# Opening weight-unit load and split, high-part-first pair matmuls, pacing of the SSD decay work, and placement of one weight split before the SSD output loop

A Trainium2 kernel in raw Bass, reviewed for correctness before it was run.

## The reference

~~~python
import math
import jax, jax.numpy as jnp
from jax import lax
import numpy as np
D_MODEL = 1024
BATCH = 1
SEQ = 256
DEPTH = 2
N_MIXERS = 2
N_CONV_LAYERS = (DEPTH + 1) // 2
N_SSD_LAYERS = DEPTH // 2
RMS_EPS = 1e-6
FFN_RESIDUAL_WEIGHT = 0.5
D_FF = 2816
SC_WIDTH = 3
SSD_EXPAND = 2
D_INNER = SSD_EXPAND * D_MODEL
SSD_HEAD_DIM = 64
SSD_HEADS = D_INNER // SSD_HEAD_DIM
SSD_GROUPS = 8
SSD_HPG = SSD_HEADS // SSD_GROUPS
D_STATE = 128
SSD_CONV_WIDTH = 4
SSD_CONV_DIM = D_INNER + 2 * SSD_GROUPS * D_STATE
SSD_IN_DIM = D_INNER + SSD_CONV_DIM + SSD_HEADS
SSD_CHUNK = 128
N_MEM = 256
XA_HEADS = 4
XA_HEAD_DIM = D_MODEL // XA_HEADS
kernel_name = "hybrid_shortconv_ssd_macaron_memxattn"
def _rmsnorm(x, g):
    xf = x.astype(jnp.float32)
    y = xf * lax.rsqrt(jnp.mean(xf * xf, axis=-1, keepdims=True) + RMS_EPS)
    return (y * g.astype(jnp.float32)).astype(x.dtype)
def _swiglu(h, w_gate_up, w_down):
    g, u = jnp.split(h @ w_gate_up, 2, axis=-1)
    return (jax.nn.silu(g) * u) @ w_down
def _causal_depthwise_conv(x, kernel):
    k = kernel.shape[0]
    return lax.conv_general_dilated(
        x, kernel[:, None, :].astype(x.dtype), window_strides=(1,),
        padding=[(k - 1, 0)], dimension_numbers=("NWC", "WIO", "NWC"),
        feature_group_count=x.shape[-1])
def _short_conv_mixer(h, w_in, kernel, w_out):
    b_gate, c_gate, v = jnp.split(h @ w_in, 3, axis=-1)
    return (b_gate * _causal_depthwise_conv(c_gate * v, kernel)) @ w_out
def _segsum_exp(a_cum):
    q = a_cum.shape[-1]
    diff = a_cum[..., :, None] - a_cum[..., None, :]
    mask = jnp.tril(jnp.ones((q, q), dtype=bool))
    return jnp.exp(jnp.where(mask, diff, -jnp.inf))
def _ssd_mixer(h, w_in, conv_kernel, conv_bias, dt_bias, a_log, d_skip, gate_norm, w_out):
    f32 = jnp.float32
    bsz, seq, _ = h.shape
    nc = seq // SSD_CHUNK
    z, xbc, dt = jnp.split(h @ w_in, [D_INNER, D_INNER + SSD_CONV_DIM], axis=-1)
    xbc = jax.nn.silu(_causal_depthwise_conv(xbc, conv_kernel) + conv_bias)
    xs, bm, cm = jnp.split(xbc, [D_INNER, D_INNER + SSD_GROUPS * D_STATE], axis=-1)
    dt = jax.nn.softplus(dt.astype(f32) + dt_bias.astype(f32))
    a = -jnp.exp(a_log.astype(f32))
    da = (dt * a).reshape(bsz, nc, SSD_CHUNK, SSD_GROUPS, SSD_HPG)
    da = da.transpose(0, 3, 4, 1, 2)
    a_cum = jnp.cumsum(da, axis=-1)
    x = xs.astype(f32).reshape(bsz, nc, SSD_CHUNK, SSD_GROUPS, SSD_HPG, SSD_HEAD_DIM)
    xdt = x * dt.reshape(bsz, nc, SSD_CHUNK, SSD_GROUPS, SSD_HPG)[..., None]
    bm = bm.astype(f32).reshape(bsz, nc, SSD_CHUNK, SSD_GROUPS, D_STATE)
    cm = cm.astype(f32).reshape(bsz, nc, SSD_CHUNK, SSD_GROUPS, D_STATE)
    decay = _segsum_exp(a_cum)
    cb = jnp.einsum("bclgn,bcsgn->bgcls", cm, bm)
    y_diag = jnp.einsum("bgcls,bgrcls,bcsgrp->bclgrp", cb, decay, xdt)
    decay_states = jnp.exp(a_cum[..., -1:] - a_cum)
    states = jnp.einsum("bcsgn,bgrcs,bcsgrp->bcgrpn", bm, decay_states, xdt)
    chunk_decay = jnp.exp(a_cum[..., -1])
    def step(prev, inp):
        st, dec = inp
        return prev * dec[..., None, None] + st, prev
    init = jnp.zeros((bsz, SSD_GROUPS, SSD_HPG, SSD_HEAD_DIM, D_STATE), f32)
    _, prev_states = lax.scan(step, init, (jnp.moveaxis(states, 1, 0),
                                           jnp.moveaxis(chunk_decay, -1, 0)))
    y_off = jnp.einsum("bclgn,cbgrpn,bgrcl->bclgrp", cm, prev_states, jnp.exp(a_cum))
    y = y_diag + y_off + x * d_skip.astype(f32).reshape(SSD_GROUPS, SSD_HPG)[:, :, None]
    y = y.reshape(bsz, seq, D_INNER) * jax.nn.silu(z.astype(f32))
    yg = y.reshape(bsz, seq, SSD_GROUPS, D_INNER // SSD_GROUPS)
    yg = yg * lax.rsqrt(jnp.mean(yg * yg, axis=-1, keepdims=True) + RMS_EPS)
    y = yg.reshape(bsz, seq, D_INNER) * gate_norm.astype(f32)
    return y.astype(h.dtype) @ w_out
def _memory_cross_attn(h, mem_n, w_q, w_kv, w_o):
    f32 = jnp.float32
    bsz, seq, _ = h.shape
    q = (h @ w_q).reshape(bsz, seq, XA_HEADS, XA_HEAD_DIM)
    k, v = jnp.split(mem_n @ w_kv, 2, axis=-1)
    k = k.reshape(bsz, N_MEM, XA_HEADS, XA_HEAD_DIM)
    v = v.reshape(bsz, N_MEM, XA_HEADS, XA_HEAD_DIM)
    s = jnp.einsum("bshd,bmhd->bhsm", q.astype(f32), k.astype(f32)) * (XA_HEAD_DIM ** -0.5)
    p = jax.nn.softmax(s, axis=-1)
    o = jnp.einsum("bhsm,bmhd->bshd", p, v.astype(f32)).reshape(bsz, seq, D_MODEL)
    return o.astype(h.dtype) @ w_o
def setup_inputs(seed: int = 0) -> dict:
    key = jax.random.key(seed)
    ks = iter(jax.random.split(key, 32))
    f32 = jnp.float32
    def nrm(shape, fan_in):
        return jax.random.normal(next(ks), shape, f32) * (fan_in ** -0.5)
    def gain(shape):
        return 1.0 + 0.02 * jax.random.normal(next(ks), shape, f32)
    x = jax.random.normal(next(ks), (BATCH, SEQ, D_MODEL), f32)
    mem = jax.random.normal(next(ks), (BATCH, N_MEM, D_MODEL), f32)
    ffn_norm = gain((DEPTH, 2, D_MODEL))
    ffn_w_gate_up = nrm((DEPTH, 2, D_MODEL, 2 * D_FF), D_MODEL)
    ffn_w_down = nrm((DEPTH, 2, D_FF, D_MODEL), D_FF)
    mix_norm = gain((DEPTH, D_MODEL))
    conv_w_in = nrm((N_CONV_LAYERS, D_MODEL, 3 * D_MODEL), D_MODEL)
    conv_kernel = nrm((N_CONV_LAYERS, SC_WIDTH, D_MODEL), SC_WIDTH)
    conv_w_out = nrm((N_CONV_LAYERS, D_MODEL, D_MODEL), D_MODEL)
    ssd_w_in = nrm((N_SSD_LAYERS, D_MODEL, SSD_IN_DIM), D_MODEL)
    ssd_conv_kernel = nrm((N_SSD_LAYERS, SSD_CONV_WIDTH, SSD_CONV_DIM), SSD_CONV_WIDTH)
    ssd_conv_bias = 0.02 * jax.random.normal(next(ks), (N_SSD_LAYERS, SSD_CONV_DIM), f32)
    dt0 = jnp.exp(jax.random.uniform(next(ks), (N_SSD_LAYERS, SSD_HEADS), f32)
                  * (math.log(0.1) - math.log(0.001)) + math.log(0.001))
    dt0 = jnp.maximum(dt0, 1e-4)
    ssd_dt_bias = dt0 + jnp.log(-jnp.expm1(-dt0))
    ssd_a_log = jnp.log(jax.random.uniform(next(ks), (N_SSD_LAYERS, SSD_HEADS), f32, 1.0, 16.0))
    ssd_d_skip = gain((N_SSD_LAYERS, SSD_HEADS))
    ssd_gate_norm = gain((N_SSD_LAYERS, D_INNER))
    ssd_w_out = nrm((N_SSD_LAYERS, D_INNER, D_MODEL), D_INNER)
    xa_norm = gain((DEPTH, D_MODEL))
    xa_mem_norm = gain((DEPTH, D_MODEL))
    xa_w_q = nrm((DEPTH, D_MODEL, D_MODEL), D_MODEL)
    xa_w_kv = nrm((DEPTH, D_MODEL, 2 * D_MODEL), D_MODEL)
    xa_w_o = nrm((DEPTH, D_MODEL, D_MODEL), D_MODEL)
    final_norm = gain((D_MODEL,))
    return {
        "x": x, "mem": mem,
        "ffn_norm": ffn_norm, "ffn_w_gate_up": ffn_w_gate_up, "ffn_w_down": ffn_w_down,
        "mix_norm": mix_norm,
        "conv_w_in": conv_w_in, "conv_kernel": conv_kernel, "conv_w_out": conv_w_out,
        "ssd_w_in": ssd_w_in, "ssd_conv_kernel": ssd_conv_kernel, "ssd_conv_bias": ssd_conv_bias,
        "ssd_dt_bias": ssd_dt_bias, "ssd_a_log": ssd_a_log, "ssd_d_skip": ssd_d_skip,
        "ssd_gate_norm": ssd_gate_norm, "ssd_w_out": ssd_w_out,
        "xa_norm": xa_norm, "xa_mem_norm": xa_mem_norm, "xa_w_q": xa_w_q,
        "xa_w_kv": xa_w_kv, "xa_w_o": xa_w_o,
        "final_norm": final_norm,
    }
def reference(x, mem, ffn_norm, ffn_w_gate_up, ffn_w_down, mix_norm,
              conv_w_in, conv_kernel, conv_w_out,
              ssd_w_in, ssd_conv_kernel, ssd_conv_bias, ssd_dt_bias, ssd_a_log,
              ssd_d_skip, ssd_gate_norm, ssd_w_out,
              xa_norm, xa_mem_norm, xa_w_q, xa_w_kv, xa_w_o, final_norm):
    for i in range(DEPTH):
        x = x + FFN_RESIDUAL_WEIGHT * _swiglu(_rmsnorm(x, ffn_norm[i, 0]),
                                              ffn_w_gate_up[i, 0], ffn_w_down[i, 0])
        h = _rmsnorm(x, mix_norm[i])
        j = i // N_MIXERS
        if i % N_MIXERS == 0:
            y = _short_conv_mixer(h, conv_w_in[j], conv_kernel[j], conv_w_out[j])
        else:
            y = _ssd_mixer(h, ssd_w_in[j], ssd_conv_kernel[j], ssd_conv_bias[j],
                           ssd_dt_bias[j], ssd_a_log[j], ssd_d_skip[j],
                           ssd_gate_norm[j], ssd_w_out[j])
        x = x + y
        x = x + _memory_cross_attn(_rmsnorm(x, xa_norm[i]), _rmsnorm(mem, xa_mem_norm[i]),
                                   xa_w_q[i], xa_w_kv[i], xa_w_o[i])
        x = x + FFN_RESIDUAL_WEIGHT * _swiglu(_rmsnorm(x, ffn_norm[i, 1]),
                                              ffn_w_gate_up[i, 1], ffn_w_down[i, 1])
    return _rmsnorm(x, final_norm)
_drawn_inputs = setup_inputs
def setup_inputs(seed=0):
    import zlib
    import numpy as np
    out = dict(_drawn_inputs(seed))
    spreads = {}
    factors = {'ffn_norm': 3.138,
     'ssd_conv_bias': 3.611,
     'ssd_d_skip': 8.0,
     'ssd_gate_norm': 4.805,
     'xa_norm': 8.0,
     'xa_mem_norm': 8.0,
     'final_norm': 2.825}
    for name, (base, spread) in spreads.items():
        noise = np.random.default_rng([zlib.crc32(name.encode()), seed]).standard_normal(out[name].shape)
        drawn = base * np.exp(spread * noise) if base else spread * noise
        out[name] = __import__('jax').numpy.asarray(drawn.astype(out[name].dtype))
    for name, factor in factors.items():
        out[name] = (out[name] * factor).astype(out[name].dtype)
    return out
~~~

## The kernel before

This version passed the check below.

Parts that the change does not touch are left out, as marked.

~~~python
from contextlib import ExitStack
import numpy as np
import concourse.bass as bass
from concourse import mybir
F32 = mybir.dt.float32
F32R = mybir.dt.float32r
ALU = mybir.AluOpType
ACT = mybir.ActivationFunctionType
AX = mybir.AxisListType
P = 128
SEQ = 256
D_MODEL = 1024
KT = D_MODEL // P
D_FF = 2816
FT = D_FF // P
N_MEM = 256
HEADS = 4
HEAD_W = D_MODEL // HEADS
GROUPS = 8
HPG = 4
HD = 64
SSD_HEADS = GROUPS * HPG
CHUNK = 128
D_INNER = SSD_HEADS * HD
IT = D_INNER // P
GW = D_INNER // GROUPS
EPS = 1e-6
UNIT_W = KT * P
DOWN_W = FT // 2 * P
SLOTS = 4
AHEAD = 3
HALF_W = UNIT_W // 2
X_CHUNKS = [(0, 1), (1, 2), (2, 4), (4, 6), (6, 8)]
N_NORMS = 11
C_GAIN = 0
C_EYE = C_GAIN + N_NORMS * KT
C_CONVK = C_EYE + P
C_SSDK = C_CONVK + KT * 3
C_SSDB = C_SSDK + 32 * 4
C_GATE = C_SSDB + 32
C_DTB = C_GATE + IT
C_ALOG = C_DTB + SSD_HEADS
C_DSKIP = C_ALOG + SSD_HEADS
C_TRI = C_DSKIP + SSD_HEADS
C_ALL = C_TRI + P
NORM_MIX0, NORM_XA0, NORM_MIX1, NORM_XA1, NORM_FINAL, NORM_MEM = 1, 2, 5, 6, 8, 9
PHASES = [
# ... lines 48 to 54 left out
LAST_NORM = 8
# ... lines 56 to 65 left out
def trunk(nc, x_t, mem_t, small, w_gu, w_down, w_conv_in, w_conv_out, w_z, w_xbc, w_dt, w_ssd_out,
# ... lines 67 to 71 left out
    with ExitStack() as ctx:
        def sb(name, shape, dt=F32):
            return ctx.enter_context(nc.sbuf_tensor(name, shape, dt))
# ... lines 75 to 79 left out
        def sem(name):
            return ctx.enter_context(nc.semaphore(name))
# ... lines 82 to 124 left out
        mx, neg_mx, tot, inv_tot = (sb(n, [P, 2]) for n in ("mx", "neg_mx", "tot", "inv_tot"))
        act_xbc = [raw[:, s, UNIT_W:UNIT_W + SEQ] for s in range(4)]
        b_nat = [f32_at(f"b_nat{i}", P, at_ + 4 * UNIT_W) for i, at_ in enumerate((w_hi_at[0], w_lo_at[0]))]
        state = f32_at("state", GW, w_hi_at[2] + 4 * UNIT_W)
        xn = sb("xn", [P, 2, GW])
        xd = sb("xd", [P, 2, GW])
# ... lines 131 to 134 left out
        mem_sq, mem_ssq = acc
        var_y, rms_y, sum_y = (sb(n, [P, 2, 2]) for n in ("var_y", "rms_y", "sum_y"))
        rms_n, rms_mem_n, var_n, root_n = (sb(n, [P, 2]) for n in ("rms_n", "rms_mem_n", "var_n", "root_n"))
        root_y = sb("root_y", [P, 2, 2])
        H = SSD_HEADS
        d = {n: sb("dt_" + n, [P, 2, H]) for n in ("sp", "nacum")}
        for i, n in enumerate(("x", "abs", "e", "u", "ln", "c", "inv")):
            c0 = UNIT_W + SEQ + i % 2 * 2 * H
            d[n] = raw[:, i // 2, c0:c0 + 2 * H].rearrange("p (c h) -> p c h", c=2)
        a_exp, e_acum, dsd, rest = (sb(n, [P, H]) for n in ("a_exp", "e_acum", "dsd", "rest"))
        da = corr[1][:, :].rearrange("p (c h) -> p c h", c=2)
        tri = cst[:, C_TRI:C_TRI + P]
        bank = [ctx.enter_context(nc.psum_tensor(f"bank{i}", [P, 512], F32)) for i in range(8)]
        mem_in, gain_in, cst_in = sem("mem_in"), sem("gain_in"), sem("cst_in")
        x_in = {k0: sem(f"x_in{k0}") for k0, _ in X_CHUNKS}
        half_in = [sem(f"half_in{n}") for n in range(2)]
        hi_half, lo_half, eye_in = sem("hi_half"), sem("lo_half"), sem("eye_in")
        landed = [sem(f"landed{s}") for s in range(SLOTS)]
        hi_ready, lo_ready = sem("hi_ready"), sem("lo_ready")
        unit_done = sem("unit_done")
        evac = [sem(f"evac{b}") for b in range(4)]
        corr_ready, t_ready = sem("corr_ready"), sem("t_ready")
        silu_ready = sem("silu_ready")
        ahi_ready, a_ready = sem("ahi_ready"), sem("a_ready")
        x_ready = sem("x_ready")
        hhi_ready, h_ready = sem("hhi_ready"), sem("h_ready")
        sq_ready, ssq_step, mem_step = sem("sq_ready"), sem("ssq_step"), sem("mem_step")
        ss_done, rms_n_ready, spread_done, rms_ready = (sem(n) for n in ("ss_done", "rms_n_ready", "spread_done", "rms_ready"))
        ones_set, pads_set = sem("ones_set"), sem("pads_set")
        dve_step, act_step, pool_step = sem("dve_step"), sem("act_step"), sem("pool_step")
        mem_hi, mem_lo = sem("mem_hi"), sem("mem_lo")
# ... lines 166 to 199 left out
        FFN_A = {0: 0, 1: FT + KT + KT, 2: 2 * FT + 2 * KT, 3: 3 * FT + 3 * KT}
        KV_PARTS = KT + 4
        CONV_SCALED, Q_SCALED = 0, KT - 1
        CONV_A, Q_A = FT, {0: FT + KT, 1: 3 * FT + 2 * KT}
        X_COUNT = {n: KT * i for i, n in enumerate(("down0", "conv_out", "down1", "down2", "down3"))}
        pair_first, pair_count = {}, 0
        for name, units, _ in PHASES:
            if name[:4] == "down" or name[:2] == "gu" or name in ("conv_in", "q0") or name in ("k0", "k1"):
                pair_first[name] = pair_count
                pair_count += KT if name in X_COUNT else units - (name == "conv_in")
# ... lines 210 to 212 left out
        OUT_NORM = {"down0": 1, "conv_out": 2, "o0": 3, "down1": 4, "down2": 5, "ssd_out": 6, "o1": 7, "down3": 8}
        SS_INDEX = {0: 0, "mem": 1, 1: 2, 2: 3, 3: 4, 4: 5, 5: 6, 6: 7, 7: 8, 8: 9}
# ... lines 215 to 218 left out
        LAST_TILE = ("down3", KT - 1)
        def x_signal(phase, k):
            if phase in X_COUNT:
                return x_ready, X_COUNT[phase] + k + 1
            b, use = bank_use(phase, k)
            return evac[b], use + 1
        FINAL_BANKS = ((2, 3), (5, 6))
        OUT_CHUNKS = ((0, 256), (256, 512), (512, 1024))
        def final_source(t, c0, c1):
            return bank[FINAL_BANKS[t][c0 // 512]][:, c0 % 512:c0 % 512 + c1 - c0]
        H_FIRST = [KT * b for b in range(LAST_NORM)]
        H_NORMED = 8
        PAIRS = GROUPS * HPG // 2
        SPREAD_FIRST = 9
        def decays_by(s):
            return min(PAIRS, max(0, 2 * (s - 5)))
        SSD_UNITS = 4 * GROUPS + KT
        SSD_STEPS = SSD_UNITS + 2
        LATE, LAST_ROOT = 5, 7
        TAIL = {"y": {7: 35}, "zs": {7: 36}, "state": {7: 36}, "y_add": {7: 36}, "yo": {6: 34, 7: 36}, "yoff": {6: 35, 7: 37},
                "square": {6: 36, 7: 38}, "root": {6: 37, 7: 38}, "yn": {5: 35, 6: 37, 7: 38}, "yt": {5: 35, 6: 38, 7: 39}, "a_rest": {5: 36, 6: 39, 7: 40}}
        STEADY = {"cb": 4, "xt": 5, "b_nat": 5, "m0": 5, "m1": 6, "xn": 6, "y": 9, "zs": 9, "state": 10, "y_add": 10, "yo": 11,
                  "yoff": 12, "square": 13, "root": 14, "yn": 15, "yt": 16, "a_rest": 17}
        due = {}
        for stage, after in STEADY.items():
            for g in range(GROUPS):
                due[stage, TAIL.get(stage, {}).get(g, 4 * g + after)] = g
        def turn_bank(g):
            return bank[5 if g < GROUPS - 1 else 7]
        def value_bank(h):
            return bank[7 if h < HEADS - 1 else 5]
        block = ctx.enter_context(nc.Block())
        @block.sync
        def _(sp):
            def load(n, src, i=0):
                at_least(sp, lo_ready, n - SLOTS + 1 + SLOTS * i)
                sp.dma_start(raw[:, n % SLOTS, 0:width[n]], src).then_inc(landed[n % SLOTS], 16)
            def load_x(k0, k1):
                sp.dma_start(x[:, k0:k1, :], x_t[:, k0:k1, :]).then_inc(x_in[k0], 16)
            def load_start(w):
                load_x(0, 1)
                load_x(1, 2)
                load_x(2, 4)
                sp.dma_start(raw[:, 1, 0:HALF_W], w[1][:, 0:HALF_W]).then_inc(half_in[1], 16)
                load_x(4, 6)
                load_x(6, 8)
                sp.dma_start(raw[:, 1, HALF_W:UNIT_W], w[1][:, HALF_W:UNIT_W]).then_inc(landed[1], 16)
                sp.wait_ge(x_in[2], 16)
                for n in range(2, SLOTS):
                    load(n, w[n])
                sp.dma_start(cst[:, C_EYE:C_CONVK], small[:, C_EYE:C_CONVK]).then_inc(eye_in, 16)
                for n in range(SLOTS, 3 * SLOTS):
                    load(n, w[n])
                    if n >= 2 * SLOTS:
                        k0 = 2 * (n - 2 * SLOTS)
                        sp.dma_start(mem[:, k0:k0 + 2, :], mem_t[:, k0:k0 + 2, :]).then_inc(mem_in, 16)
                sp.dma_start(cst[:, C_CONVK:C_ALL], small[:, C_CONVK:C_ALL]).then_inc(cst_in, 16)
            def load_z():
                for s in range(16):
                    load(first["z"] + s, w_z[s])
                    for g in range(GROUPS):
                        if s == min(SPREAD_FIRST + g, 15):
                            if g == 0:
                                sp.wait_ge(rows_out, 16)
                            source = rows_d[:, HPG * g:HPG * g + HPG, :].rearrange("c h i -> c (h i)")
                            sp.dma_start(decay[:, g], source.unsqueeze(0).broadcast_to((P, 2, HPG * CHUNK))).then_inc(spread_in[g], 16)
            def load_phase(name, w, units):
                n0 = first[name]
                if name == "gu0":
                    load_start(w)
                else:
                    for s in range(SLOTS):
                        load(n0 + s, w[s])
                if units == 2 * SLOTS:
                    for s in range(SLOTS, units):
# ... lines 294 to 300 left out
            for name, units, _ in PHASES:
# ... lines 302 to 309 left out
                if name == "ssd_out":
                    sp.dma_start(mem[:, :, :], mem_t).then_inc(mem_in, 16)
            for c, (c0, c1) in enumerate(OUT_CHUNKS):
                sp.wait_ge(out_ready, c + 1)
                sp.dma_start(out_t[:, 0, c0:c1], final[:, 0, c0:c1]).then_inc(out_landed, 16)
                if c < len(OUT_CHUNKS) - 1:
                    sp.wait_ge(out_ready_act, c + 1)
                    sp.dma_start(out_t[:, 1, c0:c1], final[:, 1, c0:c1]).then_inc(out_landed, 16)
            sp.wait_ge(out_landed, 16 * 2 * len(OUT_CHUNKS))
        @block.scalar
        def _(act):
            def copy(out, in_, scale=1.0):
                return nc.scalar.activation(out, in_, ACT.Copy, scale=scale)
            def split(n, i=0):
                if n >= n_units:
                    return
                s = n % SLOTS
                act.wait_ge(landed[s], 16 * (n // SLOTS + 1) + 16 * i)
                at_least(act, unit_done, n - SLOTS + 1 + SLOTS * i)
                copy(w_hi[s][:, 0:width[n]], raw[:, s, 0:width[n]]).then_inc(hi_ready, 1)
            def norm(b):
                act.wait_ge(spread_done, SS_INDEX[b] + 1)
# ... lines 332 to 349 left out
            def new_h(b, k):
                copy(h_hi[:, k, :], x[:, k, :], gain(b, k)).then_inc(hhi_ready, 1)
            def a_part(j, count, src, signal, i=None):
                act.wait_ge(*signal)
                copy(a_hi[:, j, :], src).then_inc(ahi_ready, 1)
            def corr_copy(b, k, n, i=0):
                act.wait_ge(unit_done, n + 1 + 4 * i)
                copy(corr[k % 2][:, :], bank[b][:, SEQ:]).then_inc(corr_ready, 1)
            def ffn_post(f, u, s, i, out):
# ... lines 359 to 522 left out
            def v_part(layer, c):
                act.wait_ge(unit_done, first[f"v{layer}"] + 4 * c + 4)
                for mt in range(2):
                    copy(v_hi[:, mt, c * 512:c * 512 + 512], bank[2 * c + mt][:, :], rms_mem_n[:, mt:mt + 1]).then_inc(kv_hi, 1)
# ... lines 527 to 540 left out
            def evict_z(c):
                act.wait_ge(unit_done, first["z"] + 4 * c + 4)
                for tt in range(2):
                    b = 2 * (c % 2) + tt
# ... lines 545 to 548 left out
            def ssd():
# ... lines 550 to 581 left out
                for t in range(SSD_STEPS):
# ... lines 583 to 591 left out
                    if G < GROUPS:
                        act.wait_ge(unit_done, nx + t + 1)
                        at_least(act, xbc_ready, t - 1)
                        nc.scalar.activation(acc[t % 2][:, :], bank[q][:, 0:SEQ], ACT.Identity, bias=col(C_SSDB, t),
# ... lines 596 to 637 left out
                for k in range(KT):
                    split(nx + SSD_UNITS + k + AHEAD)
                    act.wait_ge(*x_signal("ssd_out", k))
                    new_h(OUT_NORM["ssd_out"], k)
                    square(OUT_NORM["ssd_out"], k)
            def silu_xbc(G, q):
                b, use = bank_use("xbc", q)
                act.wait_ge(evac[b], use + G + 1)
                if q == 0:
                    at_least(act, cb_done, 2 * G)
                elif q == 1:
                    at_least(act, yo_done, G - 2)
                else:
                    at_least(act, xt_done, G)
                out = c_t[G % 3] if q == 1 else act_xbc[q]
                nc.scalar.activation(out, acc[q % 2][:, :], ACT.Silu).then_inc(xbc_ready, 1)
            nc.scalar.dma_start(cst[:, 0:C_EYE], small[:, 0:C_EYE]).then_inc(gain_in, 16)
            nc.scalar.dma_start(raw[:, 0, 0:HALF_W], w_gu[0][0][:, 0:HALF_W]).then_inc(half_in[0], 16)
            act.wait_ge(ones_set, 1)
            copy(corr[0][:, 0:P], ones[:, :])
            nc.scalar.dma_start(raw[:, 0, HALF_W:UNIT_W], w_gu[0][0][:, HALF_W:UNIT_W]).then_inc(landed[0], 16)
            def half_split(n, part):
                if part == 0:
                    act.wait_ge(half_in[n], 16)
                    copy(w_hi[n][:, 0:HALF_W], raw[:, n, 0:HALF_W]).then_inc(hi_half, 1)
                else:
                    act.wait_ge(landed[n], 16)
                    copy(w_hi[n][:, HALF_W:UNIT_W], raw[:, n, HALF_W:UNIT_W]).then_inc(hi_ready, 1)
            act.wait_ge(gain_in, 16)
            for k in range(KT):
                if k in x_in:
                    act.wait_ge(x_in[k], 16)
                new_h(0, k)
                if k in (0, 1):
                    half_split(0, k)
                if k in (3, 5):
                    half_split(1, (k - 3) // 2)
            split(2)
            for k in range(3):
                square(0, k)
            split(3)
            square(0, 3)
            ffn(0)
            conv()
            act.wait_ge(cst_in, 16)
            attention(0)
            ffn(1)
            ffn(2)
            ssd()
            attention(1)
            ffn(3)
            act.wait_ge(var_ready, 1)
# ... lines 690 to 698 left out
        def _(dve):
# ... lines 700 to 706 left out
            def stt(out, a, scalar, b, op0=ALU.mult, op1=ALU.mult):
                return nc.vector.scalar_tensor_tensor(out=out, in0=a, scalar=scalar, in1=b, op0=op0, op1=op1)
            def rest_of(lo, value, hi):
                return tt(lo, value, hi.bitcast(F32), ALU.subtract)
            def split(n, i=0):
                if n >= n_units:
                    return
                s = n % SLOTS
                dve.wait_ge(hi_ready, n + 1 + SLOTS * i)
                rest_of(w_lo[s][:, 0:width[n]], raw[:, s, 0:width[n]], w_hi[s][:, 0:width[n]]).then_inc(lo_ready, 1)
            def new_h(b, k):
                dve.wait_ge(hhi_ready, H_FIRST[b] + k + 1)
                stt(h_lo[:, k, :], x[:, k, :], gain(b, k), h_hi[:, k, :].bitcast(F32), op1=ALU.subtract).then_inc(h_ready, 1)
            def inverse_root(r, v, sums, w, share):
                i32 = mybir.dt.int32
# ... lines 722 to 730 left out
            def norm_final():
# ... lines 732 to 740 left out
                stt(r, w, 1.5, r, op0=ALU.add).then_inc(rms_n_ready, 1)
            def norm(b, out=None):
                dve.wait_ge(ss_done, SS_INDEX[b] + 1)
                inverse_root((rms_n if out is None else out)[:, :], var_n[:, :], bank[4][:, 256:260].rearrange("p (a b) -> p a b", a=2)[:, :, 0],
# ... lines 745 to 810 left out
            def project_out(phase, per_tile, banks, scale):
                n0 = first[phase]
                for k in range(KT):
# ... lines 814 to 816 left out
                    if (phase, k) == LAST_TILE:
                        dve.wait_ge(unit_done, n0 + 2 * k + 2)
                        tt(acc[k % 2][:, :], bank[b][:, 0:SEQ], scale[:, :]).then_inc(evac[b], 1)
                        dve.wait_ge(evac[b], use + 1)
# ... lines 821 to 827 left out
                    elif scale is not None:
                        dve.wait_ge(unit_done, n0 + k + 1)
                        tt(acc[k % 2][:, :], bank[b][:, 0:SEQ], scale[:, :]).then_inc(evac[b], 1)
                        dve.wait_ge(evac[b], use + 1)
                        tt(x[:, k, :], x[:, k, :], acc[k % 2][:, :], ALU.add).then_inc(x_ready, 1)
                    else:
                        dve.wait_ge(unit_done, n0 + k + 1)
                        tt(x[:, k, :], bank[b][:, 0:SEQ], x[:, k, :], ALU.add).then_inc(evac[b], 1)
                    if (k or phase[0] != "o") and (k < KT - 1 or OUT_NORM[phase] > 7):
# ... lines 837 to 847 left out
            def conv():
                n0 = first["conv_in"]
                for t in range(3 * KT):
# ... lines 851 to 873 left out
                    else:
# ... lines 875 to 879 left out
                        else:
                            dve.wait_ge(unit_done, n0 + t + 1)
                            tt(t2[j % 2][:, :], bank[b][:, 0:SEQ], acc[0][:, :]).then_inc(evac[b], 1)
                            split(n0 + t - 1 + AHEAD)
                        split(n0 + t + AHEAD)
                project_out("conv_out", 1, 4, rms)
            def softmax_max(layer, h):
# ... lines 887 to 889 left out
                step(nc.vector.tensor_reduce(mx[:, :], bank[5][:, :].rearrange("p (a n) -> p a n", a=2), AX.X, ALU.max))
                nc.vector.tensor_scalar(neg_mx[:, :], mx[:, :], -1.0, None, ALU.mult).then_inc(max_ready, 1)
            def softmax_norm(layer, h):
                dve.wait_ge(exp_ready, 2 * (HEADS * layer + h) + 2)
# ... lines 894 to 897 left out
            def pt_part(layer, h):
                dve.wait_ge(pthi_ready, HEADS * layer + h + 1)
                rest_of(pt_lo[:, :, :], bank[6][:, :].rearrange("p (a n) -> p a n", a=2), pt_hi[:, :, :]).then_inc(pt_ready, 1)
            def o_part(layer, h):
                dve.wait_ge(ohi_ready, HEADS * layer + h + 1)
# ... lines 903 to 907 left out
            def attention(layer):
                n0 = first[f"q{layer}"]
                for s in range(24):
# ... lines 911 to 924 left out
                    if s < KT:
# ... lines 926 to 931 left out
                        else:
                            dve.wait_ge(unit_done, n0 + s + 1)
                            at_least(dve, a_ready, Q_A[layer] + s - 1)
                            tt(t2[s % 2][:, :], bank[b][:, 0:SEQ], rms_k[:, :]).then_inc(evac[b], 1)
# ... lines 936 to 941 left out
                    elif s < 2 * KT:
# ... lines 943 to 951 left out
                        dve.wait_ge(kv_hi, KV_PARTS * layer + k + 1)
                        rest_of(k_lo[:, k, :], gate[s % 2][:, :], k_hi[:, k, :]).then_inc(k_ready, 1)
                    else:
                        if s == 17:
# ... lines 956 to 987 left out
            def dt_x_part():
                dve.wait_ge(dt_done, 1)
                for c in range(2):
                    step(stt(d["x"][:, c, :], bank[7][:, c * P:c * P + H], rms_n[:, c:c + 1],
                             cst[:, C_DTB:C_DTB + H], op1=ALU.add))
                stt(d["abs"][:, :, :], d["x"][:, :, :], -1.0, d["x"][:, :, :], op1=ALU.max).then_inc(dt_x, 1)
            def dt_chain():
                dve.wait_ge(dt_e, 2)
                nc.vector.tensor_scalar(d["u"][:, :, :], d["e"][:, :, :], 1.0, None, ALU.add).then_inc(dt_u, 1)
                dve.wait_ge(dt_u, 1)
                step(stt(d["c"][:, :, :], d["u"][:, :, :], -1.0, d["e"][:, :, :], op0=ALU.add, op1=ALU.subtract))
# ... lines 999 to 1007 left out
            def acum_chain():
                dve.wait_ge(acum_done, 1)
                nc.vector.tensor_scalar(d["nacum"][:, :, :], bank[7][:, 256:256 + 2 * H].rearrange("p (c h) -> p c h", c=2),
                                        -1.0, None, ALU.mult).then_inc(acum_ready, 1)
                dve.wait_ge(acum_ready, 1)
                tt(rest[:, :], bank[7][:, 256 + 2 * H:256 + 3 * H], d["nacum"][:, 0, :], ALU.add).then_inc(acum_ready, 1)
# ... lines 1014 to 1027 left out
            def ssd():
# ... lines 1029 to 1109 left out
                            tt(cb[:, :].rearrange("p (c n) -> p c n", c=2), bank[6][:, 0:SEQ].rearrange("p (c n) -> p c n", c=2),
                               tri.unsqueeze(1).broadcast_to((P, 2, P))).then_inc(cb_ready, 1)
                            dve.wait_ge(cb_ready, g + 1)
                        if q in (1, 2):
                            c = q - 1
                            dve.wait_ge(decay_ready, 2 * g + 2)
                            at_least(dve, y_done, g - 1)
                            tt(m[g % 2][:, c * 512:c * 512 + 512].rearrange("p (r n) -> p r n", r=HPG),
                               decay[:, g, c, :].rearrange("p (r n) -> p r n", r=HPG),
                               cb[:, c * P:c * P + P].unsqueeze(1).broadcast_to((P, HPG, P))).then_inc(m_ready, 1)
                        if q == 2:
                            dve.wait_ge(xn_ready, g + 1)
                            at_least(dve, state_done, g)
                            tt(xs.rearrange("p (r n) -> p r n", r=HPG),
                               xn[:, 0, :].rearrange("p (r n) -> p r n", r=HPG), heads_over(dsd, g)).then_inc(xs_ready, 1)
                for k in range(KT):
                    dve.wait_ge(unit_done, nx + SSD_UNITS + k + 1)
                    b, use = bank_use("ssd_out", k)
                    tt(x[:, k, :], bank[b][:, k // 4 * SEQ:k // 4 * SEQ + SEQ], x[:, k, :], ALU.add).then_inc(evac[b], 1)
                    split(nx + SSD_UNITS + k + AHEAD)
                    new_h(OUT_NORM["ssd_out"], k)
            nc.vector.memset(ones[:, :], 1.0).then_inc(ones_set, 1)
            step(nc.vector.memset(padded[:, 0:4], 0.0))
            def half_split(n, part):
                if part == 0:
                    dve.wait_ge(hi_half, n + 1)
                    rest_of(w_lo[n][:, 0:HALF_W], raw[:, n, 0:HALF_W], w_hi[n][:, 0:HALF_W]).then_inc(lo_half, 1)
                else:
                    dve.wait_ge(hi_ready, n + 1)
                    rest_of(w_lo[n][:, HALF_W:UNIT_W], raw[:, n, HALF_W:UNIT_W], w_hi[n][:, HALF_W:UNIT_W]).then_inc(lo_ready, 1)
            dve.wait_ge(gain_in, 16)
            for k in range(KT):
                if k in x_in:
                    dve.wait_ge(x_in[k], 16)
                new_h(0, k)
                if k in (0, 1):
                    half_split(0, k)
                if k in (3, 5):
                    half_split(1, (k - 3) // 2)
            split(2)
            ffn(0)
            dve.wait_ge(cst_in, 16)
            conv()
            attention(0)
            ffn(1)
            ffn(2)
            ssd()
            attention(1)
            ffn(3)
            norm_final()
            dve.wait_ge(rms_n_ready, SS_INDEX[NORM_FINAL] + 1)
            dve.wait_ge(turned, 1)
            for c0, c1 in OUT_CHUNKS:
                nc.vector.tensor_scalar(final[:, 0, c0:c1], final_source(0, c0, c1), rms_n[:, 0:1], None, ALU.mult).then_inc(out_ready, 1)
        @block.gpsimd
        def _(pool):
# ... lines 1166 to 1239 left out
            for k in range(KT):
                a_part(lambda t, k=k: t[:, k, :], CONV_A + k, t2[k % 2][:, :])
            project_out("conv_out")
            attention(0)
            ffn(1)
            ffn(2)
            ssd()
            attention(1)
            ffn(3)
        @block.tensor
        def _(pe):
            def mm(out, lhs, rhs, start, stop, check=False):
                return nc.tensor.matmul(out, lhs, rhs, start=start, stop=stop, skip_group_check=check)
            def three(out, lh, ll, rh, rl, start, stop, check=False):
                mm(out, lh, rh, start, False, check)
                mm(out, lh, rl, False, False, check)
                return mm(out, ll, rh, False, stop, check)
            def pairs(out, s, r, ks, k0, start, stop, ready=None):
                for k in ks:
                    if ready:
                        pe.wait_ge(*ready(k))
                    mm(out[:, :], w_hi[s][:, k * P:k * P + P], r[:, :, k0 + k, :], start and k == ks[0], False)
                for k in ks:
                    ins = mm(out[:, SEQ:], w_lo[s][:, k * P:k * P + P], r[:, 0, k0 + k, :], False, stop and k == ks[-1])
                return ins
            def half(out, k):
                return out[:, k // 4 * SEQ:k // 4 * SEQ + SEQ]
            def unit(n, out, blocks, k0, r, start, stop, i=0, ready=None, check=False, part=None):
                s = n % SLOTS
                pe.wait_ge(lo_ready, n + 1 + SLOTS * i)
                for k in part or range(blocks):
                    if ready:
                        pe.wait_ge(ready[0], ready[1] + k0 + k + 1)
                    w = slice(k * P, k * P + P)
                    ins = three(out[:, 0:SEQ], w_hi[s][:, w], w_lo[s][:, w], r[:, 0, k0 + k, :], r[:, 1, k0 + k, :],
                                start and k == 0, stop and k == blocks - 1, check)
                if k == blocks - 1:
                    ins.then_inc(unit_done, 1)
            def pair_unit(n, out, blocks, k0, r, start, stop, i=0, ready=None, part=None):
                pe.wait_ge(lo_ready, n + 1 + SLOTS * i)
                ks = part or range(blocks)
                ins = pairs(out, n % SLOTS, r, ks, k0, start and ks[0] == 0, stop and ks[-1] == blocks - 1,
                            ready and (lambda k: (ready[0], ready[1] + k0 + k + 1)))
                if ks[-1] == blocks - 1:
                    ins.then_inc(unit_done, 1)
            def two_units(n, name, t, i):
                outs = []
                for u in range(2):
                    outs.append(free(name, t + u, i=i))
                    pe.wait_ge(hi_ready, n + u + 1 + SLOTS * i)
                    for k in range(KT):
                        mm(outs[u][:, :], w_hi[(n + u) % SLOTS][:, k * P:k * P + P], h[:, :, k, :], k == 0, False)
                for u in range(2):
                    pe.wait_ge(lo_ready, n + u + 1 + SLOTS * i)
                    for k in range(KT):
                        ins = mm(outs[u][:, SEQ:], w_lo[(n + u) % SLOTS][:, k * P:k * P + P], h[:, 0, k, :], False, k == KT - 1)
                    ins.then_inc(unit_done, 1)
            def whole_tile(n, out, i=0):
                blocks = FT // 2
                for u in range(2):
                    pe.wait_ge(hi_ready, n + u + 1 + SLOTS * i)
                    for k in range(blocks):
                        mm(out[:, :], w_hi[(n + u) % SLOTS][:, k * P:k * P + P], a[:, :, u * blocks + k, :], u == 0 and k == 0, False)
                for u in range(2):
                    pe.wait_ge(lo_ready, n + u + 1 + SLOTS * i)
                    for k in range(blocks):
                        ins = mm(out[:, SEQ:], w_lo[(n + u) % SLOTS][:, k * P:k * P + P], a[:, 0, u * blocks + k, :],
                                 False, u == 1 and k == blocks - 1)
                    ins.then_inc(unit_done, 1)
            def half_units():
                for t, part in ((0, range(4)), (1, range(4)), (0, range(4, 6)), (1, range(4, 6)), (0, range(6, KT)), (1, range(6, KT))):
                    if part[0] == 0:
                        pe.wait_ge(lo_half, t + 1)
                    else:
                        pe.wait_ge(lo_ready, t + 1)
                    ins = pairs(bank[t], t, h, part, 0, part[0] == 0, part[-1] == KT - 1, lambda k: (h_ready, k + 1))
                    if part[-1] == KT - 1:
                        ins.then_inc(unit_done, 1)
            def opening(one_unit, name, b):
                if b == 0:
                    half_units()
                    one_unit(2, bank[2], KT, 0, h, True, True)
                    one_unit(3, bank[3], KT, 0, h, True, True)
                    one_unit(4, free(name, 4), KT, 0, h, True, True)
                    norm_sums(b)
                    one_unit(5, free(name, 5), KT, 0, h, True, True)
                    pe.wait_ge(eye_in, 16)
                    norm_spread(b)
                    for t in range(6, 8):
                        one_unit(t, free(name, t), KT, 0, h, True, True)
                    return
                for part in (range(KT - 1), range(KT - 1, KT)):
                    for t in range(2):
                        out = free(name, t) if part[0] == 0 else bank[t]
                        one_unit(first[name] + t, out, KT, 0, h, True, True, ready=(h_ready, H_FIRST[b]), part=part)
                norm_sums(b)
                one_unit(first[name] + 2, free(name, 2), KT, 0, h, True, True)
                norm_spread(b)
                one_unit(first[name] + 3, free(name, 3), KT, 0, h, True, True)
            def norm_sums(b):
                at_least(pe, rms_ready, SS_INDEX[b])
# ... lines 1341 to 1363 left out
            def ffn(f):
# ... lines 1365 to 1372 left out
                half = FT // 2
                def pair(i, ready):
                    for t in range(2):
                        out = free(name, t, 2, i)
# ... lines 1377 to 1424 left out
            def attention(layer):
# ... lines 1426 to 1465 left out
                for t in range(KT):
                    output_tile(layer, t, early + 2 if t < 3 else 0, KT)
            def output_tile(layer, t, k0, k1):
                n = first[f"o{layer}"] + t
                if k0 == 0:
                    free(f"o{layer}", t)
                    pe.wait_ge(lo_ready, n + 1)
                for k in range(k0, k1):
                    if t == 0 and k % 2 == 0:
# ... lines 1475 to 1478 left out
                if k1 == KT:
                    ins.then_inc(unit_done, 1)
            def wait_v(layer, c):
                for mt in range(2):
                    vb, use = bank_use(f"v{layer}", 2 * c + mt)
                    pe.wait_ge(evac[vb], use + 1)
            def wide_unit(n, outs, k0, l_hi, l_lo, start, stop, ready=None, part=range(2)):
                s = n % SLOTS
                pe.wait_ge(lo_ready, n + 1)
                for k in part:
                    if ready:
                        pe.wait_ge(ready[0], ready[1] + k0 + k + 1)
                    w = slice(k * 512, k * 512 + 512)
                    for t in range(2):
# ... lines 1493 to 1495 left out
                if k == 1:
                    ins.then_inc(unit_done, 1)
            def second_halves(ks, part):
                for k in ks:
                    out = bank[k] if k < 4 else free("ssd_out", k)
                    unit(first["xbc"] + SSD_UNITS + k, half(out, k), KT, KT, a, False, True,
                         ready=(yt_ready, 0) if k == 0 else None, check=True, part=part)
            def ssd():
# ... lines 1504 to 1506 left out
                for s in range(16):
# ... lines 1508 to 1523 left out
                    if s == 3:
                        pe.wait_ge(da_ready, 1)
                        for cc in range(2):
                            mm(bank[7][:, 256 + cc * H:256 + cc * H + H], tri, da[:, cc, 0:H], True, True)
                            mm(bank[7][:, cc * P:cc * P + P], da[:, cc, :], tri, True, True)
                        mm(bank[7][:, 256 + 2 * H:256 + 3 * H], ones[:, :], da[:, 0, 0:H], True, True).then_inc(acum_done, 1)
                nx = first["xbc"]
                for t in range(SSD_STEPS):
# ... lines 1532 to 1552 left out
                    if ("yt", t) in due:
# ... lines 1554 to 1557 left out
                        else:
                            pe.wait_ge(y_added, GROUPS)
                        pe.wait_ge(xn_ready, min(g + 3, GROUPS))
                        pe.wait_ge(xd_ready, min(g + 3, GROUPS))
                        for u in range(2):
                            for c in range(2):
# ... lines 1564 to 1566 left out
                    if ("y", t) in due:
# ... lines 1568 to 1571 left out
                        at_least(pe, yoff_ready, g)
                        mm(bank[4][:, 0:GW], b_nat[g % 2], xs, True, True).then_inc(state_done, 1)
                        pe.wait_ge(m_ready, 2 * g + 2)
                        pe.wait_ge(xn_ready, g + 1)
# ... lines 1576 to 1581 left out
                    if ("yo", t) in due:
                        g = due["yo", t]
                        pe.wait_ge(st_ready, g + 1)
                        mm(bank[4][:, 256:512], c_t[g % 3][:, P:2 * P], state, True, True).then_inc(yo_done, 1)
                    g = G - 1
                    if 0 <= g < GROUPS and q == 1:
# ... lines 1588 to 1638 left out
def kernel(**inputs):
# ... lines 1640 to 1660 left out
    arrays = {
# ... lines 1662 to 1670 left out
        "w_dt": _units(np.tile(ssd_in[:, D_INNER + 4096:], (1, P // SSD_HEADS))),
# ... lines 1672 to 1679 left out
    args = [nc.dram_tensor(k, v.shape, F32, kind="ExternalInput").ap() for k, v in arrays.items()]
    out = nc.dram_tensor("out_t", (P, 2, D_MODEL), F32, kind="ExternalOutput").ap()
    rows_d = nc.dram_tensor("rows_d", (2, SSD_HEADS, CHUNK), F32, kind="Internal").ap()
# ... lines 1683 to 1686 left out
~~~

## The change

The change loads weight unit 1 whole and in order, so only unit 0 keeps the two-half path at the start. `pair_unit` starts its matmuls on the high weight part as soon as ScalarE has made it, and waits for the low part only before the low-part matmuls. The SSD decays are spread at one and a half per step over the rest of the z phase instead of two. VectorE makes the first split of the SSD output tail before it waits for the first output tile, so the weight pipeline does not stall there.

~~~diff
--- before.py
+++ after.py
@@ -146,9 +146,9 @@
         tri = cst[:, C_TRI:C_TRI + P]
         bank = [ctx.enter_context(nc.psum_tensor(f"bank{i}", [P, 512], F32)) for i in range(8)]
         mem_in, gain_in, cst_in = sem("mem_in"), sem("gain_in"), sem("cst_in")
         x_in = {k0: sem(f"x_in{k0}") for k0, _ in X_CHUNKS}
-        half_in = [sem(f"half_in{n}") for n in range(2)]
+        half_in = sem("half_in")
         hi_half, lo_half, eye_in = sem("hi_half"), sem("lo_half"), sem("eye_in")
         landed = [sem(f"landed{s}") for s in range(SLOTS)]
         hi_ready, lo_ready = sem("hi_ready"), sem("lo_ready")
         unit_done = sem("unit_done")
@@ -230,9 +230,9 @@
         H_NORMED = 8
         PAIRS = GROUPS * HPG // 2
         SPREAD_FIRST = 9
         def decays_by(s):
-            return min(PAIRS, max(0, 2 * (s - 5)))
+            return min(PAIRS, max(0, (3 * (s - 5) + 1) // 2))
         SSD_UNITS = 4 * GROUPS + KT
         SSD_STEPS = SSD_UNITS + 2
         LATE, LAST_ROOT = 5, 7
         TAIL = {"y": {7: 35}, "zs": {7: 36}, "state": {7: 36}, "y_add": {7: 36}, "yo": {6: 34, 7: 36}, "yoff": {6: 35, 7: 37},
@@ -258,12 +258,11 @@
             def load_start(w):
                 load_x(0, 1)
                 load_x(1, 2)
                 load_x(2, 4)
-                sp.dma_start(raw[:, 1, 0:HALF_W], w[1][:, 0:HALF_W]).then_inc(half_in[1], 16)
                 load_x(4, 6)
                 load_x(6, 8)
-                sp.dma_start(raw[:, 1, HALF_W:UNIT_W], w[1][:, HALF_W:UNIT_W]).then_inc(landed[1], 16)
+                load(1, w[1])
                 sp.wait_ge(x_in[2], 16)
                 for n in range(2, SLOTS):
                     load(n, w[n])
                 sp.dma_start(cst[:, C_EYE:C_CONVK], small[:, C_EYE:C_CONVK]).then_inc(eye_in, 16)
@@ -651,28 +650,27 @@
                     at_least(act, xt_done, G)
                 out = c_t[G % 3] if q == 1 else act_xbc[q]
                 nc.scalar.activation(out, acc[q % 2][:, :], ACT.Silu).then_inc(xbc_ready, 1)
             nc.scalar.dma_start(cst[:, 0:C_EYE], small[:, 0:C_EYE]).then_inc(gain_in, 16)
-            nc.scalar.dma_start(raw[:, 0, 0:HALF_W], w_gu[0][0][:, 0:HALF_W]).then_inc(half_in[0], 16)
+            nc.scalar.dma_start(raw[:, 0, 0:HALF_W], w_gu[0][0][:, 0:HALF_W]).then_inc(half_in, 16)
             act.wait_ge(ones_set, 1)
             copy(corr[0][:, 0:P], ones[:, :])
             nc.scalar.dma_start(raw[:, 0, HALF_W:UNIT_W], w_gu[0][0][:, HALF_W:UNIT_W]).then_inc(landed[0], 16)
-            def half_split(n, part):
+            def half_split(part):
                 if part == 0:
-                    act.wait_ge(half_in[n], 16)
-                    copy(w_hi[n][:, 0:HALF_W], raw[:, n, 0:HALF_W]).then_inc(hi_half, 1)
+                    act.wait_ge(half_in, 16)
+                    copy(w_hi[0][:, 0:HALF_W], raw[:, 0, 0:HALF_W]).then_inc(hi_half, 1)
                 else:
-                    act.wait_ge(landed[n], 16)
-                    copy(w_hi[n][:, HALF_W:UNIT_W], raw[:, n, HALF_W:UNIT_W]).then_inc(hi_ready, 1)
+                    act.wait_ge(landed[0], 16)
+                    copy(w_hi[0][:, HALF_W:UNIT_W], raw[:, 0, HALF_W:UNIT_W]).then_inc(hi_ready, 1)
             act.wait_ge(gain_in, 16)
             for k in range(KT):
                 if k in x_in:
                     act.wait_ge(x_in[k], 16)
                 new_h(0, k)
-                if k in (0, 1):
-                    half_split(0, k)
-                if k in (3, 5):
-                    half_split(1, (k - 3) // 2)
+                if k in (0, 3):
+                    half_split(k // 3)
+            split(1)
             split(2)
             for k in range(3):
                 square(0, k)
             split(3)
@@ -1121,32 +1119,33 @@
                             dve.wait_ge(xn_ready, g + 1)
                             at_least(dve, state_done, g)
                             tt(xs.rearrange("p (r n) -> p r n", r=HPG),
                                xn[:, 0, :].rearrange("p (r n) -> p r n", r=HPG), heads_over(dsd, g)).then_inc(xs_ready, 1)
+                split(nx + SSD_UNITS + AHEAD)
                 for k in range(KT):
                     dve.wait_ge(unit_done, nx + SSD_UNITS + k + 1)
                     b, use = bank_use("ssd_out", k)
                     tt(x[:, k, :], bank[b][:, k // 4 * SEQ:k // 4 * SEQ + SEQ], x[:, k, :], ALU.add).then_inc(evac[b], 1)
-                    split(nx + SSD_UNITS + k + AHEAD)
+                    if k:
+                        split(nx + SSD_UNITS + k + AHEAD)
                     new_h(OUT_NORM["ssd_out"], k)
             nc.vector.memset(ones[:, :], 1.0).then_inc(ones_set, 1)
             step(nc.vector.memset(padded[:, 0:4], 0.0))
-            def half_split(n, part):
+            def half_split(part):
                 if part == 0:
-                    dve.wait_ge(hi_half, n + 1)
-                    rest_of(w_lo[n][:, 0:HALF_W], raw[:, n, 0:HALF_W], w_hi[n][:, 0:HALF_W]).then_inc(lo_half, 1)
+                    dve.wait_ge(hi_half, 1)
+                    rest_of(w_lo[0][:, 0:HALF_W], raw[:, 0, 0:HALF_W], w_hi[0][:, 0:HALF_W]).then_inc(lo_half, 1)
                 else:
-                    dve.wait_ge(hi_ready, n + 1)
-                    rest_of(w_lo[n][:, HALF_W:UNIT_W], raw[:, n, HALF_W:UNIT_W], w_hi[n][:, HALF_W:UNIT_W]).then_inc(lo_ready, 1)
+                    dve.wait_ge(hi_ready, 1)
+                    rest_of(w_lo[0][:, HALF_W:UNIT_W], raw[:, 0, HALF_W:UNIT_W], w_hi[0][:, HALF_W:UNIT_W]).then_inc(lo_ready, 1)
             dve.wait_ge(gain_in, 16)
             for k in range(KT):
                 if k in x_in:
                     dve.wait_ge(x_in[k], 16)
                 new_h(0, k)
-                if k in (0, 1):
-                    half_split(0, k)
-                if k in (3, 5):
-                    half_split(1, (k - 3) // 2)
+                if k in (0, 3):
+                    half_split(k // 3)
+            split(1)
             split(2)
             ffn(0)
             dve.wait_ge(cst_in, 16)
             conv()
@@ -1253,13 +1252,15 @@
             def three(out, lh, ll, rh, rl, start, stop, check=False):
                 mm(out, lh, rh, start, False, check)
                 mm(out, lh, rl, False, False, check)
                 return mm(out, ll, rh, False, stop, check)
-            def pairs(out, s, r, ks, k0, start, stop, ready=None):
+            def pairs(out, s, r, ks, k0, start, stop, ready=None, lows=None):
                 for k in ks:
                     if ready:
                         pe.wait_ge(*ready(k))
                     mm(out[:, :], w_hi[s][:, k * P:k * P + P], r[:, :, k0 + k, :], start and k == ks[0], False)
+                if lows:
+                    pe.wait_ge(*lows)
                 for k in ks:
                     ins = mm(out[:, SEQ:], w_lo[s][:, k * P:k * P + P], r[:, 0, k0 + k, :], False, stop and k == ks[-1])
                 return ins
             def half(out, k):
@@ -1275,12 +1276,12 @@
                                 start and k == 0, stop and k == blocks - 1, check)
                 if k == blocks - 1:
                     ins.then_inc(unit_done, 1)
             def pair_unit(n, out, blocks, k0, r, start, stop, i=0, ready=None, part=None):
-                pe.wait_ge(lo_ready, n + 1 + SLOTS * i)
+                pe.wait_ge(hi_ready, n + 1 + SLOTS * i)
                 ks = part or range(blocks)
                 ins = pairs(out, n % SLOTS, r, ks, k0, start and ks[0] == 0, stop and ks[-1] == blocks - 1,
-                            ready and (lambda k: (ready[0], ready[1] + k0 + k + 1)))
+                            ready and (lambda k: (ready[0], ready[1] + k0 + k + 1)), (lo_ready, n + 1 + SLOTS * i))
                 if ks[-1] == blocks - 1:
                     ins.then_inc(unit_done, 1)
             def two_units(n, name, t, i):
                 outs = []
@@ -1305,20 +1306,20 @@
                     for k in range(blocks):
                         ins = mm(out[:, SEQ:], w_lo[(n + u) % SLOTS][:, k * P:k * P + P], a[:, 0, u * blocks + k, :],
                                  False, u == 1 and k == blocks - 1)
                     ins.then_inc(unit_done, 1)
-            def half_units():
-                for t, part in ((0, range(4)), (1, range(4)), (0, range(4, 6)), (1, range(4, 6)), (0, range(6, KT)), (1, range(6, KT))):
+            def first_unit():
+                for part in (range(4), range(4, 6), range(6, KT)):
                     if part[0] == 0:
-                        pe.wait_ge(lo_half, t + 1)
+                        pe.wait_ge(lo_half, 1)
                     else:
-                        pe.wait_ge(lo_ready, t + 1)
-                    ins = pairs(bank[t], t, h, part, 0, part[0] == 0, part[-1] == KT - 1, lambda k: (h_ready, k + 1))
-                    if part[-1] == KT - 1:
-                        ins.then_inc(unit_done, 1)
+                        pe.wait_ge(lo_ready, 1)
+                    ins = pairs(bank[0], 0, h, part, 0, part[0] == 0, part[-1] == KT - 1, lambda k: (h_ready, k + 1))
+                ins.then_inc(unit_done, 1)
             def opening(one_unit, name, b):
                 if b == 0:
-                    half_units()
+                    first_unit()
+                    one_unit(1, bank[1], KT, 0, h, True, True)
                     one_unit(2, bank[2], KT, 0, h, True, True)
                     one_unit(3, bank[3], KT, 0, h, True, True)
                     one_unit(4, free(name, 4), KT, 0, h, True, True)
                     norm_sums(b)
~~~

## The check

The check is the build for the chip, then a run in the instruction-level simulator with its race detector on. The run must end, and the outputs must be finite and agree with the reference within bounds. The ways it can end:

A. it passes
B. a data race: two accesses to the same memory (SBUF, PSUM or DRAM) that nothing orders, a PSUM bank conflict among them
C. a semaphore race: a wait that different increments can meet, or an increment or clear that is not ordered with a wait and can change what the wait sees
D. deadlock or hang: instructions wait on each other for ever, whether the build finds the cycle, the simulator stops, or the run times out
E. NaN or inf turns up in an output or on the way
F. wrong values: finite, but they differ from the reference by more than the check allows
G. a read of memory that was never written or still holds another tile's data, or an access out of bounds
H. the build refuses the kernel: no space, an operand or instruction that the hardware rules do not allow, or a check of the builder such as low-precision accumulation
I. the chip stops the program with an error

## The review, before the run

**Opening, unit 1.** `load(1, w[1])` gives the target 1-4+1 = -2, as trivially met as the existing `load(2, ...)`. One DMA raises `landed[1]` to 16, and ScalarE's `split(1)` waits for 16*(1//4+1) = 16. The next user of slot 1 is unit 5, which waits for `lo_ready` 2. Safe.

**Opening, unit 0.** `half_split(k // 3)` runs as part 0 at k=0 and part 1 at k=3 on both engines. `half_in`, `hi_half` and `lo_half` each have one producer and a wait for one event. `hi_ready` rises 1 (unit 0), 2 (`split(1)`), 3 (`split(2)`). VectorE waits for 1, 2, 3 in the same order, so the counters still match unit numbers.

**`first_unit`.** Blocks 0..3 cover columns 0..511, which is HALF_W, and wait for `lo_half` 1. Blocks 4..7 wait for `lo_ready` 1. The start flag is set only at block 0 and stop only in the last low matmul. One `unit_done` follows, and `one_unit(1, bank[1], ...)` adds the second. All eight `h_ready` values have been waited for by then.

**`pair_unit`.** The high matmuls read `w_hi`, written by ScalarE before `hi_ready` n+1. The low matmuls read `w_lo` after `pe.wait_ge(*lows)`. VectorE also reads `w_hi` in `rest_of`, but two reads do not conflict. Slot reuse is still guarded by ScalarE's `at_least(act, unit_done, n - SLOTS + 1 ...)`, and `unit_done` comes after the lows.

The lost edge is that VectorE work between split n-1 and split n no longer precedes the high matmuls. What could have leaned on it is bank release and the moving operand. Most visible calls take the bank through `free(...)`, and `evac` is raised by the evacuating read; for `b == 0`, `opening` passes `bank[1]` to `bank[3]` directly, at their first use. The operand has `ready=(h_ready, ...)` where it is fresh. `two_units` and `whole_tile` already used this `hi_ready`-first shape. The k-phase operand waits lie in hidden lines, though `mem_lo` exists as a signal for them. No new cycle arises: `lo_ready` n+1 already implied `hi_ready` n+1, and TensorE signals nothing between the two waits.

**Moved split in `ssd`.** The unit is nx+40+3 = nx+43. VectorE waits for `hi_ready` nx+44. ScalarE makes that split before its first `x_signal("ssd_out", 0)` wait, and needs `unit_done` nx+40, meaning unit nx+39, a first-half unit. Its load needs `lo_ready` nx+40. None of these needs the first SSD output evacuation, so there is no cycle. `if k:` removes the duplicate, so the count stays eight. The `w_lo` slot last served unit nx+39, which is finished by then.

**`decays_by`.** For s=5..16 the old values are 0, 2, 4, 6, 8, 10, 12, 14, 16, 16, 16, 16. The new values are 0, 2, 3, 5, 6, 8, 9, 11, 12, 14, 15, 16. The new count never exceeds the old, so no decay is asked for sooner against `spread_in`. Groups 6 and 7 are broadcast at z step 15 on the sync queue, which runs ahead of compute.

Consumers wait explicitly with `dve.wait_ge(decay_ready, 2 * g + 2)`. The total must still reach 16, inside the 16 z steps or after them. If step s issues `range(decays_by(s), decays_by(s + 1))`, step 15 issues pair 15 and the total is 16. If it issued up to `decays_by(s)`, the value at 15 is 15 and the last group would wait for ever unless the rest is issued after the loop.

The loop is not shown. Eleven steps (5..15) at 1.5 have room for the 16 pairs, which would fit the first reading.

**Numerics.** The products and the accumulation order within each bank are unchanged. No shape or dtype changes.

**Least trust.** The hidden users of `decays_by`, then any hidden pair operand that leaned on the early `lo_ready` wait.

A 84%, B 4%, C 2%, D 6%, E 1%, F 1%, G 1%, H 1%, I 0%

Forecast: A

## The result

The version passed the check. It also gave the right result on a Trainium2 chip.

## Which parts matter

Each of these was run through the same check:

- the change without its part at lines 1262 to 1320 (from `for k in ks:`) of the kernel before: deadlocked ("DeadlockException: Deadlock detected! / simulate(): machine quiescent with 19 timeline(s) still parked — deadlock: /   core 0 I-3398: parked on SemWait { wait: SyncWait { sync_type: semaphore, id: 123, ant_name: Some("corr_ready"), wait_mode: sem_ge_imm, wait_value: Some(1), wait_reg: None }, receive_overhead_ns: 7 }")

## Why

**The opening had to change on all engines together.** After the change, VectorE raises `lo_half` once. `half_split(k // 3)` runs part 0 only at k=0, and part 0 alone carries `.then_inc(lo_half, 1)`. `first_unit` asks for exactly that with `pe.wait_ge(lo_half, 1)` and takes the other two parts after `pe.wait_ge(lo_ready, 1)`.

The run with the TensorE part left out keeps the old `half_units`, and it deadlocked. The first tuple there, `(0, range(4))`, waits for `lo_half` 1. The second, `(1, range(4))`, waits for `lo_half` 2 through `pe.wait_ge(lo_half, t + 1)`.

In the code shown, VectorE's only increment of `lo_half` stands ahead of `ffn(0)` and brings it to 1. No second one follows, so this is a missing increment, not a cycle. Unit 0 gets its `unit_done` only at `(0, range(6, KT))`, after the stuck wait, so `unit_done` stays at 0.

`corr_copy` waits for `unit_done` of at least 1 before it raises `corr_ready`. That agrees with the parked wait for `corr_ready` 1 in the message. The part of the message that is printed does not name the TensorE wait, and the lines that wait for `corr_ready` are not printed, so the link is a reading of the code.

**Counts of units.** `half_units` raised `unit_done` twice. `first_unit` raises it once, after its loop, and `one_unit(1, bank[1], KT, 0, h, True, True)` restores the second. Unit 1 passes no `ready`, but `first_unit` has already waited for all eight `h_ready` values. `split(1)` before `split(2)` on both engines keeps `hi_ready` and `lo_ready` equal to unit number plus one.

**Accumulation over three parts.** The start flag in `first_unit` is `part[0] == 0`, so it is set once in bank 0. A start on a later part would overwrite earlier sums: by the Trainium skill's "PSUM — Partial Sum Buffer", such a matmul clears the written bits and overwrites. On the chip that would give finite wrong values (not run).

**`pair_unit`.** The high matmuls read `w_hi` after `hi_ready` n+1. The low ones read `w_lo` after `pe.wait_ge(*lows)`. Dropping `lows` while keeping the early start would leave `pair_unit` without a wait of its own between VectorE's write of `w_lo` and its read (not run).

Reuse of either slot goes through ScalarE's `at_least(act, unit_done, n - SLOTS + 1 + SLOTS * i)`, and VectorE inherits it by waiting for `hi_ready`. The pass, with the race detector on, found no moving operand or bank that depended on the old, later wait.

**The moved split.** It handles unit nx+43 and waits for `hi_ready` nx+44. ScalarE issues `split(nx + SSD_UNITS + k + AHEAD)` ahead of `act.wait_ge(*x_signal("ssd_out", k))`, and that split needs `unit_done` nx+40. VectorE's first output wait is for nx+41, so the move waits on nothing that VectorE has still to release. `if k:` prevents a second split of the same unit, which would put `lo_ready` one ahead of the units (not run).

**`decays_by`.** The new values never exceed the old and reach 15 at s=15 and 16 at s=16. The last group needs `decay_ready` 16. The pass shows that the total is reached; the loop using the function is not printed.

The left-out run settles only that the TensorE part is needed with the rest. It does not separate the `pair_unit` change from `first_unit`, and it says nothing on the moved split or the decays by themselves.

## On a chip

A simulator pass leaves open whether the chip's own timing, now with TensorE starting earlier, meets a hazard that the simulator does not model; here a Trainium2 run also gave the right result. The Trainium skill's "PSUM — Partial Sum Buffer" says reads near the edge of a bank collision can be wrong without an error, so on the chip it takes a comparison of values, as was made, to show it. Nothing shown says how many chip runs were made.

## The review in hindsight

The forecast was right. The deciding step was counting each start-up semaphore on its new terms: "`half_in`, `hi_half` and `lo_half` each have one producer and a wait for one event", followed by the check that `first_unit` waits for `lo_half` 1 and that `one_unit(1, bank[1], ...)` supplies the second `unit_done`. The left-out run fails on the same count, since the old TensorE code asks `lo_half` for 2.

The treatment of `pair_unit` was also sound. It named what the earlier start no longer orders, namely bank release and the moving operand, and closed each from visible lines as far as they went. The moved split was worked out with unit numbers, and ScalarE's matching split was found to stand before ScalarE's first output wait.

For `decays_by` the review set out two readings of the hidden loop, held that one would starve the last group unless the rest is issued after the loop, and chose the other because 5..15 have room for the 16 pairs. The pass shows only that the total is reached; the loop itself remains unseen. One statement was wrong without harm: "The products and the accumulation order within each bank are unchanged" does not hold for bank 1. The old `half_units` took unit 1 in three parts, each with its high matmuls and then its low ones, while `one_unit(1, bank[1], ...)` takes the unit in one call, so its sums are added in another order. The check passed with that order.

## What to carry to other kernels

When a start-up path is cut from two units to one, recount every semaphore on the producing and the consuming engine together: the run that kept the old consumer deadlocked, and its visible symptom was a wait on a different semaphore. Trace such a report back through `unit_done`-style counters to the wait that can never be met. When a single early wait is split in two, check that each operand read still has its own wait, and that the signal freeing the slot comes after the last read.
